# A change to a kernel

A Trainium2 kernel in raw Bass. Each change is traced through the code before it is run; then its result is given, and at the end why.

## The inputs

From the reference program:

~~~python
D_MODEL = 1024
BATCH = 1
SEQ = 512
DEPTH = 2
HEAD_DIM = 64
N_DIFF = 4
DIFF_V = 2 * HEAD_DIM
N_FOX = 8
N_SB = 8
N_BRANCH = 3
D_FF = 2816
Q_BLOCK = 128
EPS = 1e-6
SUBLN_EPS = 1e-5
A_QK = N_DIFF * 2 * HEAD_DIM
W_A = N_DIFF * DIFF_V
W_B = N_FOX * HEAD_DIM
W_C = N_SB * HEAD_DIM
IN_SIZES = (A_QK, A_QK, W_A, W_B, W_B, W_B, N_FOX, W_C, W_C, W_C, N_BRANCH * D_MODEL)
N_IN = 9 * 512 + N_FOX + N_BRANCH * D_MODEL
kernel_name = "hybrid_diff_fox_stickbreak_macaron"
_drawn_inputs = setup_inputs
def setup_inputs(seed: int = 0) -> dict:
    key = jax.random.key(seed)
    ks = jax.random.split(key, 24)
    f32 = jnp.float32
    def nrm(k, shape, fan_in):
        return jax.random.normal(k, shape, f32) * fan_in ** -0.5
    def gain(k, shape):
        return 1.0 + 0.05 * jax.random.normal(k, shape, f32)
    return {
        "x": jax.random.normal(ks[0], (BATCH, SEQ, D_MODEL), f32),
        "ffn1_norm": gain(ks[1], (DEPTH, D_MODEL)),
        "ffn1_w1": nrm(ks[2], (DEPTH, D_MODEL, D_FF), D_MODEL),
        "ffn1_w3": nrm(ks[3], (DEPTH, D_MODEL, D_FF), D_MODEL),
        "ffn1_w2": nrm(ks[4], (DEPTH, D_FF, D_MODEL), D_FF),
        "mix_norm": gain(ks[5], (DEPTH, D_MODEL)),
        "w_in": nrm(ks[6], (DEPTH, D_MODEL, N_IN), D_MODEL),
        "forget_bias": jax.random.uniform(ks[7], (DEPTH, N_FOX), f32, 1.0, 4.0),
        "diff_lq1": 0.1 * jax.random.normal(ks[8], (DEPTH, HEAD_DIM), f32),
        "diff_lk1": 0.1 * jax.random.normal(ks[9], (DEPTH, HEAD_DIM), f32),
        "diff_lq2": 0.1 * jax.random.normal(ks[10], (DEPTH, HEAD_DIM), f32),
        "diff_lk2": 0.1 * jax.random.normal(ks[11], (DEPTH, HEAD_DIM), f32),
        "diff_subln": gain(ks[12], (DEPTH, DIFF_V)),
        "proj_a": nrm(ks[13], (DEPTH, W_A, D_MODEL), W_A),
        "proj_b": nrm(ks[14], (DEPTH, W_B, D_MODEL), W_B),
        "proj_c": nrm(ks[15], (DEPTH, W_C, D_MODEL), W_C),
        "w_out": nrm(ks[16], (DEPTH, D_MODEL, D_MODEL), D_MODEL),
        "ffn2_norm": gain(ks[17], (DEPTH, D_MODEL)),
        "ffn2_w1": nrm(ks[18], (DEPTH, D_MODEL, D_FF), D_MODEL),
        "ffn2_w3": nrm(ks[19], (DEPTH, D_MODEL, D_FF), D_MODEL),
        "ffn2_w2": nrm(ks[20], (DEPTH, D_FF, D_MODEL), D_FF),
        "final_norm": gain(ks[21], (D_MODEL,)),
    }
def setup_inputs(seed=0):
    import zlib
    import numpy as np
    out = dict(_drawn_inputs(seed))
    spreads = {}
    factors = {'diff_lq1': 3.531, 'diff_lk2': 3.203}
    for name, (base, spread) in spreads.items():
        noise = np.random.default_rng([zlib.crc32(name.encode()), seed]).standard_normal(out[name].shape)
        drawn = base * np.exp(spread * noise) if base else spread * noise
        out[name] = __import__('jax').numpy.asarray(drawn.astype(out[name].dtype))
    for name, factor in factors.items():
        out[name] = (out[name] * factor).astype(out[name].dtype)
    return out
~~~

## The kernel

This version passes the check below. Parts that the changes do not touch are left out, as marked.

~~~python
from contextlib import ExitStack, contextmanager
import math
import numpy as np
import concourse.bass as bass
from concourse import mybir
F32 = mybir.dt.float32
F32R = mybir.dt.float32r
BF16 = mybir.dt.bfloat16
F16 = mybir.dt.float16
ACT = mybir.ActivationFunctionType
ALU = mybir.AluOpType
AX_X = mybir.AxisListType.X
P = 128
D_MODEL, SEQ, DEPTH, D_FF = 1024, 512, 2, 2816
# ... lines 15 to 19 left out
NQ = SEQ // P
# ... lines 21 to 30 left out
W2_UNITS = 3
DOWN_UNITS = W2_UNITS * ND
PAIR_UNITS = 2 * W2_UNITS
FFN_UNITS = UP_UNITS + DOWN_UNITS
HEAD_UNITS = 9
TAIL_UNITS = 9
MIXER_UNITS = HEAD_UNITS * NT + TAIL_UNITS * ND // 2 + ND
LAYER_UNITS = 2 * FFN_UNITS + MIXER_UNITS
N_UNITS = DEPTH * LAYER_UNITS
PLAIN = 3
HALF = SEQ // 2
PIECES = 7
assert UP_UNITS % RAWS == 0 and 2 * PLAIN % SLOTS == 0 and MIXER_UNITS % SLOTS == 2
Q_OFF = [P * (NQ * (NQ + 1) - (i + 1) * (i + 2)) // 2 for i in range(NQ)]
K_OFF = [P * (j * NQ - j * (j - 1) // 2) for j in range(NQ)]
TRI = P * NQ * (NQ + 1) // 2
PT_OFF, PT_SIZE = K_OFF, TRI
V_COLS = 3 * 2 * SEQ
GAINS = 3 * DEPTH + 1
P_GAIN = 0
P_SUBLN = P_GAIN + GAINS * ND
P_FB = P_SUBLN + DEPTH
P_WF = P_FB + DEPTH * N_FOX
P_LAM = P_WF + DEPTH * ND * N_FOX
P_END = P_LAM + 4 * DEPTH
C_IDENT, C_ONES, C_SEL = 0, P, 2 * P
C_ADD = C_SEL + N_FOX + N_DIFF
C_MASK = C_ADD + N_FOX + N_DIFF
C_EPS = C_MASK + 4
C_END = C_EPS + 2
# ... lines 61 to 66 stand in the diff
LATE = tuple(range(PLAIN, NF, 2))
GROUPS = (LATE[:4], LATE[4:8])
PLAIN_DOWN = (0, 1, *range(2, NF - 2, 2), *LATE[8:-1], NF - 2, NF - 1)
N_PLAIN = len(PLAIN_DOWN)
FIRST_PLACE = 3 * UNIT // 4
LAST_SLOT = 3
LAST_PLACES = (6, 0, 1, 2, 3, 0, 1)
LAST_RIGHT = 2
LEFT_FIRST, LEFT_AHEAD = 4, 5
assert N_PLAIN + 2 * 4 == NF and 2 * N_PLAIN == 3 * UNIT + 4
LANDINGS = tuple(DEPTH * (2 * (UP_UNITS // RAWS + DOWN_UNITS // RAWS) + HEAD_UNITS * NT // SLOTS + TAIL_UNITS // SLOTS
                              + (TAIL_UNITS * (ND // 2 - 1) + RAWS - 1 - k) // RAWS + (ND + SLOTS - 1 - k) // SLOTS)
                 for k in range(SLOTS))
ALIBI_L, ALIBI_R = 4 * N_FOX, 5 * N_FOX
STORES = (0, 2, 4, 6, 8)
ROW_BANKS = (3, 0, 1, 5)
IDLE_PRODUCTS = 14
def lam_init(layer):
    return 0.8 - 0.6 * math.exp(-0.3 * layer)
class Steps:
    def __init__(self):
        self.n = 0
    def next(self, n=1):
        self.n += n
        return self.n
class Counts:
    def __init__(self, eng, sems):
        self.eng = eng
        self.reg, self.more, self.base = {}, {}, {}
        for s in sems:
# ... lines 97 to 114 left out
            self.more[s] = 0
            self.base[s] = None
    def read(self):
        for s in self.reg:
            self.base[s] = None
    @contextmanager
    def turns(self, first, last):
        self.fold()
        with self.eng.Fori(first, last) as i:
            self.read()
            yield i
            self.fold()
        self.read()
def trunk(nc, x, stream, params, const, const_r, const_b, out):
    ctx = ExitStack()
    with ctx:
        def sb(name, cols, dt=F32):
            return ctx.enter_context(nc.sbuf_tensor(name, [P, cols], dt))
        def sb_two(name, cols):
            with nc.sbuf_tensor(name + "_whole", [P, cols], F32) as values:
                pass
            return values, sb(name, cols, F32R)
        def o_at(branch, t, part):
            return ((2 * branch + part) * NT + t) * SEQ
        QK = o_at(3, 0, 0)
        PT_HI = QK + QK_TILES * SEQ
        PT_LO = PT_HI + PT_SIZE
        AREA = PT_LO + PT_SIZE + 2 * P
        assert AREA >= NF * 2 * SEQ
        M_HI, M_LO, SPARE = QK, QK + ND * SEQ, QK + 2 * ND * SEQ
        h = sb("h", ND * SEQ)
# ... lines 146 to 165 stand in the diff
        bias = v_area_whole[:, 2 * SEQ:3 * SEQ]
        forget_y, forget_soft, forget_neg = (v_area_whole[:, 3 * SEQ + k * NT * N_FOX:3 * SEQ + (k + 1) * NT * N_FOX]
                                             for k in range(3))
        forget_tokens, run = (v_area_whole[:, k * SEQ:(k + 1) * SEQ] for k in (4, 5))
        run_rounded = v_area[:, 0:SEQ]
        before_b, causal_w = masks[:, 0:NQ * P], masks[:, MASK_ZEROS:]
        ident, ones = (cst[:, c:c + P] for c in (C_IDENT, C_ONES))
        def g_hi(f):
            return area[:, f * 2 * SEQ:f * 2 * SEQ + SEQ]
        def g_lo(f):
            return area[:, f * 2 * SEQ + SEQ:(f + 1) * 2 * SEQ]
        def half(hd):
            return slice(hd * HEAD, (hd + 1) * HEAD)
        def qk_tile(n):
            return area[:, QK + n * SEQ:QK + (n + 1) * SEQ]
        def q_twice(branch, hd):
            return qk_tile(branch % 2 * 8 + hd)
        def k_both(branch, hd):
            return qk_tile(branch % 2 * 8 + 2 + hd)
        def q_rest(branch, hd):
            return qk_tile(16 + hd if branch == 2 else branch * 8 + 4 + hd)
        def k_bias(branch, hd):
            return qk_tile(branch * 8 + 6 + hd)
        def val(branch, part):
            at = (2 * branch + part) * SEQ
            return v_area[:, at:at + SEQ]
        def val_block(t, branch, part, j):
            at = o_at(branch, t, part) + j * P
            return area[:, at:at + P]
        def val_parts(t, j, part):
            at = j * P + part * HEAD
            return area[:, o_at(1, t, 0):o_at(3, t, 0)].rearrange("p (b n) -> p b n", n=NT * SEQ)[:, :, at:at + HEAD]
        def val_banks(before):
            return (0, AUX, 1, 0) if before else (0, OB, 1, AUX)
        def tile(k):
            return scratch[:, k * SEQ:(k + 1) * SEQ]
# ... lines 202 to 205 left out
        def tokens(piece, k):
            if piece == FIRST:
                return token_half(k, 0)
            return token_half(k + 4, 0) if piece == SECOND_LATE else token_half(k + 4, 1)
        ACROSS, TURNED, ALL = range(3)
        SUMS_AT = (NF - 1) * 2 * SEQ
        def token_sum(which, k, tail=False):
            parts = []
            for part in range(2):
                m = (which * 2 + part) * 4 + k
                if m < V_COLS // HALF:
                    parts.append(v_area[:, m * HALF:(m + 1) * HALF])
                elif m < 23 or tail:
                    at = SUMS_AT + (m - V_COLS // HALF) * HALF if m < 23 else SPARE
                    parts.append(area[:, at:at + HALF])
                else:
                    parts.append(scratch_r[:, 6 * SEQ:6 * SEQ + HALF])
            return parts
        def whole(which, k, tail=False):
# ... lines 225 to 228 left out
            return area_whole[:, at:at + HALF]
        DIFF, SCALED, SECOND, OWN, LAST = range(5)
        DOWN = 2
        def hidden_half(group, k, right):
            f, at = GROUPS[group][k], right * HALF
            return g_hi(f)[:, at:at + HALF], g_lo(f)[:, at:at + HALF]
        def hidden_whole(group, k, right):
            at = GROUPS[group][k] * 2 * SEQ + SEQ + right * HALF
            return area_whole[:, at:at + HALF]
        def hidden_sum(which, k):
            at, last_two = k * HALF, (ND - 2) * SEQ + k * HALF
            if which == SECOND:
                return hidden_half(0, k, 1)
            if which == DIFF:
                return v_area[:, at:at + HALF], v_area[:, 4 * HALF + at:4 * HALF + at + HALF]
            if which == OWN:
                return v_area[:, 8 * HALF + at:8 * HALF + at + HALF], u_lo[:, last_two:last_two + HALF]
            return u_hi[:, last_two:last_two + HALF], area[:, NF * 2 * SEQ + at:NF * 2 * SEQ + at + HALF]
        def hidden_sum_whole(which, k):
            at, last_two = k * HALF, (ND - 2) * SEQ + k * HALF
            if which == SECOND:
                return hidden_whole(0, k, 1)
            if which == DIFF:
                return v_area_whole[:, 4 * HALF + at:4 * HALF + at + HALF]
            if which == OWN:
                return u_lo_whole[:, last_two:last_two + HALF]
            return area_whole[:, NF * 2 * SEQ + at:NF * 2 * SEQ + at + HALF]
        def down_banks(s):
            return ((6, 7, 3, 2), (5, 4, 0, 1))[s]
        def place(n):
            return (n + FIRST_PLACE) % PIECES
        def half_bank(b):
            return ps[:, b, 0:HALF]
        def banks(s):
# ... lines 263 to 270 stand in the diff
            k, b = divmod(m, 3)
            at = first_values_at(k)
            if n % 3 or b:
                return w[:, at + b * P:at + (b + n) * P]
            return w[:, at:at + n // 3 * FIRST_COLS].rearrange("p (k c) -> p k c", c=FIRST_COLS)[:, :, 0:VALUE_COLS]
        def forget_columns(w, k, n):
            at = first_values_at(k)
            return w[:, at:at + n * FIRST_COLS].rearrange("p (k c) -> p k c", c=FIRST_COLS)[:, :, VALUE_COLS:]
        def raw_values(slot_of, b, n):
            raw = w_raw[:, (slot_of * UNIT + b) * P:(slot_of * UNIT + b + n) * P]
            return raw if n % 3 else raw.rearrange("p (k c) -> p k c", c=VALUE_COLS)
        def raw_piece(unit, part):
            at = unit * UNIT * P + part * SEQ
            return w_raw[:, at:at + SEQ]
        def raws(pair):
            return 2 * pair, 2 * pair + 1
        def third_place(tail):
            if tail == DOWN:
                return tile(6)
            return area_whole[:, SPARE + HALF:SPARE + HALF + SEQ] if tail else tile(4)
        def piece_source(n, units, tail=False):
            if n == 2:
                return third_place(tail)
            which, part = ((0, 0), (1, 0), None, (0, 1), (0, 0), (0, 1), (1, 1))[n]
            return raw_piece(units[which], part)
        TURNS = (3, 6, 0, 1, 2, 7, 4, 5)
        def turn_banks(n):
            return [TURNS[(3 * n + k) % 8] for k in range(3)]
        def tail_raws(p, n, count=2):
            return tuple((9 * (p - 1) + 2 * n + k) % RAWS for k in range(count))
        def gate_tile(s):
# ... lines 302 to 312 left out
        def first_square(d):
            return (tile(4), tile(6), square_home, rstd[:])[d % 4]
        prob = [scratch[:, 2 * SEQ:2 * SEQ + TRI], scratch[:, 2 * SEQ + TRI:2 * SEQ + 2 * TRI]]
        acc = tile(7)
        acc_hi, acc_lo = (w[:, W_COLS - SEQ:W_COLS] for w in (w_hi, w_lo))
# ... lines 318 to 320 left out
        def row_result(a, b):
            at = ND * HALF + (2 * a + b) * SEQ
            return scratch[:, at:at + SEQ]
        mean_log, row_rstd = stat[:, 0:2], stat[:, 2:4]
        token_rstd = lam[:, 12:12 + NQ]
# ... lines 326 to 328 left out
        ps = ctx.enter_context(nc.psum_tensor("ps", [P, 8, SEQ], F32))
# ... lines 330 to 344 left out
        w_hi_set = sem("w_hi_set")
        w_set = sem("w_set")
# ... lines 347 to 355 left out
        u_hi_set = sem("u_hi_set")
# ... lines 357 to 420 left out
        def _(sp):
# ... lines 422 to 425 left out
            counts = Counts(sp, [w_set])
# ... lines 427 to 433 left out
            sp.dma_start(cst[:], const).then_inc(cst_landed, 16)
            load(2, 2)
            sp.dma_start(scratch[:, 0:ROUNDED * P], const_r).then_inc(small_landed, 16)
            sp.dma_start(scratch[:, 1024:1024 + SEQ], const_b).then_inc(small_landed, 16)
# ... lines 438 to 440 left out
            def load_next(unit, k):
                sp.wait_ge(w_set, counts.next(w_set))
# ... lines 443 to 447 left out
            def up_loads(base, order):
# ... lines 449 to 452 left out
                def pair_loads(unit, k):
                    sp.wait_ge(w_set, counts.next(w_set, PIECES))
# ... lines 455 to 460 left out
            def down_loads(base, final=False):
                load_next(base + 4, 0)
                load_next(base + 5, 1)
                for n in range(ND // 2):
# ... lines 465 to 468 left out
                    sp.wait_ge(w_set, counts.next(w_set, PIECES))
                    load_at(at, other)
                    load_at(at + 1, other + 1)
                    if n == ND // 2 - 1:
                        counts.skip(w_set)
# ... lines 474 to 477 left out
            def tail_loads(base):
                def pieces_made():
                    sp.wait_ge(w_set, counts.next(w_set, PIECES))
# ... lines 481 to 512 left out
            for first, end in zip(STORES, STORES[1:]):
                at = slice(first * HALF, end * HALF)
                sp.wait_ge(y_set, end)
                sp.dma_start(out[:, at], scratch[:, at]).then_inc(stored, 16)
# ... lines 517 to 525 left out
        def _(pool):
            pool.memset(area[:, 0:SEQ].bitcast(F32), 0.0).then_inc(warm_set, 1)
            pool.memset(masks[:, P:MASK_ZEROS + (NQ - 1) * P], 0.0).then_inc(zeros_set, 1)
# ... lines 529 to 532 left out
                pool.memset(q_rest(2, 1)[half(0), :].bitcast(F32), 0.0).then_inc(pads_set, 1)
        @block.tensor
        def _(pe):
            c = Counts(pe, [acc_lo_set, g_part_set, snap_set, w_set, u_set, acc_set, rstd_set, hid_set, g_set, h_set, staged,
                            rows_set, alibi_set, qk_set, v_set, token_rstd_set, max_set, prob_set, pt_set, o_sq, o_rstd, o_norm,
                            o_whole_set, o_set, tail_read, m_set, pads_set])
            def three(dst, hi, lo, x_hi, x_lo, start, stop, **kw):
                pe.matmul(dst, hi, x_hi, start=start, stop=False, **kw)
                pe.matmul(dst, hi, x_lo, start=False, stop=False, **kw)
                return pe.matmul(dst, lo, x_hi, start=False, stop=stop, **kw)
            def u(k):
                return u_hi[:, k * SEQ:(k + 1) * SEQ], u_lo[:, k * SEQ:(k + 1) * SEQ]
            def u_unit(bank, k, part=(0, UNIT), first=False):
                if part[0] == 0:
                    pe.wait_ge(w_set, c.next(w_set))
                for b in range(*part):
                    if first:
                        pe.wait_ge(u_set, c.next(u_set))
                    last = three(ps[:, bank, :], slot(w_hi, k, b), slot(w_lo, k, b), *u(b),
                                 start=b == 0, stop=b == UNIT - 1)
                return last
            def whole_sum_of_squares():
                pe.wait_ge(acc_set, c.next(acc_set, ND))
                pe.matmul(ps[:, 7, :], ones, acc, start=True, stop=True).then_inc(ms_set, 1)
            def sum_of_squares():
                c.skip(acc_set, ND)
                pe.wait_ge(acc_lo_set, c.next(acc_lo_set))
                pe.matmul(ps[:, 7, :], ones_r[:], acc_hi, start=True, stop=False)
                pe.matmul(ps[:, 7, :], ones_r[:], acc_lo, start=False, stop=True).then_inc(ms_set, 1)
            def product(n, dst, x, start, at_place=None):
# ... lines 563 to 570 stand in the diff
                pair(banks(s), first)
            def pair(of, first=False, tail=False):
                both, late, across = (half_bank(b) for b in of)
                product(0, both, lambda k: tokens(FIRST, k), True)
                if first:
                    pe.wait_ge(u_set, c.next(u_set, 4))
                product(1, across, lambda k: token_sum(ACROSS, k, tail), True)
                pe.wait_ge(snap_set, c.next(snap_set))
                if first:
                    pe.wait_ge(u_set, c.next(u_set, 4))
                product(2, both, lambda k: token_sum(TURNED, k, tail), False)
                product(3, late, lambda k: tokens(SECOND_LATE, k), True)
                pe.wait_ge(snap_set, c.next(snap_set, 2))
                if first:
                    pe.wait_ge(u_set, c.next(u_set, 8))
                product(4, both, lambda k: token_half(k, 1), False)
                product(5, across, lambda k: tokens(BOTH_LATE, k), False)
                pe.wait_ge(snap_set, c.next(snap_set))
                product(6, both, lambda k: token_sum(ALL, k, tail), False)
            def plain_down(k, of, first):
                pe.wait_ge(w_set, c.next(w_set))
                for b in range(4 if k == LAST_SLOT else UNIT):
                    d, m = divmod(k * UNIT + b, N_PLAIN)
                    if first and d == 0:
                        pe.wait_ge(g_set, c.peek(g_set, m + 1))
                    f = PLAIN_DOWN[m]
                    last = three(ps[:, of[d], :], slot(w_hi, k, b), slot(w_lo, k, b), g_hi(f), g_lo(f),
                                 start=m == 0, stop=m == N_PLAIN - 1, skip_group_check=True)
                last.then_inc(unit_done, 1)
            def down_pair(n):
# ... lines 601 to 631 left out
            def last_plain(k, b, right):
# ... lines 633 to 635 left out
                return three(half_bank(bank), slot(w_hi, k, b), slot(w_lo, k, b), g_hi(f)[:, at], g_lo(f)[:, at],
                             start=m == 0, stop=m == N_PLAIN - 1, skip_group_check=True)
            def last_down_pair():
# ... lines 639 to 645 left out
                pe.wait_ge(w_set, c.next(w_set))
                for b in range(N_PLAIN - UNIT):
                    f = PLAIN_DOWN[UNIT + b]
                    three(first, slot(w_hi, 1, b), slot(w_lo, 1, b), g_hi(f), g_lo(f), start=False,
                          stop=UNIT + b == N_PLAIN - 1, skip_group_check=True)
# ... lines 651 to 654 left out
                c.skip(w_set)
# ... lines 656 to 662 left out
                c.skip(w_set)
# ... lines 664 to 702 left out
            def ffn(order, first=False, final=False):
                c.skip(w_set, order.index(0))
                u_unit(0, 0, first=True).then_inc(unit_done, 1)
                c.skip(w_set, order.index(1) - order.index(0) - 1)
                if first:
                    pe.wait_ge(first_half_set, 1)
                    for b in range(UNIT // 2):
                        three(ps[:, 1, :], slot(w_hi, 1, b), slot(w_lo, 1, b), *u(b), start=b == 0, stop=False)
                    pe.wait_ge(w_set, c.next(w_set))
# ... lines 712 to 715 left out
                c.skip(w_set, 1 - order.index(1))
# ... lines 717 to 748 left out
            def scores(branch, hd):
# ... lines 750 to 753 left out
                elif branch == 0:
                    pe.wait_ge(max_set, c.next(max_set, NQ))
                score_products((q_twice(branch, hd), q_rest(branch, hd)), (k_both(branch, hd), k_bias(branch, hd)))
            def turn_probs(buf):
                for i in range(NQ):
# ... lines 759 to 763 left out
            def turn_rstd():
                pe.wait_ge(rstd_set, c.next(rstd_set))
                for j in range(NQ):
                    last = pe.transpose(ps[:, SB0, j * P:(j + 1) * P], rstd[:, j * P:(j + 1) * P], ident)
                last.then_inc(rstd_turned, 1)
            def value_steps(begin, end, before):
                for n in range(begin, end):
# ... lines 771 to 780 left out
                    if n in (0, 4, 10):
                        pe.wait_ge(w_set, c.next(w_set))
                    b = 2 * UNIT + 3 * k if k < 3 else 3 * k - UNIT
                    begin_at, n_cols = (b * P, VALUE_COLS) if before else (first_values_at(k), FIRST_COLS)
                    of, dst = slice(begin_at, begin_at + n_cols), ps[:, val_banks(before)[j], 0:n_cols]
                    pe.matmul(dst, x_hi, w_hi[:, of], start=k == 0, stop=False)
                    pe.matmul(dst, x_lo, w_hi[:, of], start=False, stop=False)
                    last = pe.matmul(dst, x_hi, w_lo[:, of], start=False, stop=k == UNIT - 1)
# ... lines 789 to 792 left out
            def weighted_products(parts):
# ... lines 794 to 796 left out
                for j, part in steps:
                    if part == 0:
                        pe.wait_ge(pt_set, c.next(pt_set))
                    n = (NQ - j) * P
                    v, at = parts(j)[part]
                    last = pe.matmul(ps[:, OB, SEQ - n:SEQ], v, area[:, at + PT_OFF[j]:at + PT_OFF[j] + n],
# ... lines 803 to 829 left out
            def rest_of_tile(t, unit, known=1):
# ... lines 831 to 841 left out
                c.skip(max_set, NQ)
            def heads(t, before, layer=0):
# ... lines 844 to 893 left out
                c.skip(max_set, 2 * NQ)
# ... lines 895 to 913 left out
            def branch_product(k0, b0, of, n, k):
                branch, b = TAIL_ORDER[n], b0 + n * NT + k
                s, b = (k0 + b // UNIT) % SLOTS, b % UNIT
                if b == 0:
                    pe.wait_ge(w_set, c.next(w_set))
                o_hi, o_lo = (area[:, o_at(branch, k, part):o_at(branch, k + 1, part)] for part in range(2))
                last = three(ps[:, of[n], :], slot(w_hi, s, b), slot(w_lo, s, b), o_hi, o_lo,
# ... lines 921 to 929 left out
            def tail():
# ... lines 931 to 961 left out
                def out_blocks(d, blocks):
                    for b in blocks:
                        if d == 0:
                            pe.wait_ge(m_set, c.next(m_set))
                        last = three(ps[:, 4 + d % 2, :], slot(w_hi, d % SLOTS, b), slot(w_lo, d % SLOTS, b),
                                     area[:, M_HI + b * SEQ:M_HI + (b + 1) * SEQ],
                                     area[:, M_LO + b * SEQ:M_LO + (b + 1) * SEQ], start=b == 0, stop=b == UNIT - 1)
                    return last
                for d in range(ND):
                    pe.wait_ge(h_set, c.next(h_set))
                    pe.wait_ge(w_set, c.next(w_set))
# ... lines 973 to 975 left out
            for _n in range(IDLE_PRODUCTS):
                pe.matmul(ps[:, 7, :], area[:, 0:P], area[:, 0:SEQ], start=True, stop=True)
# ... lines 978 to 998 left out
        def keys(part, j):
            return area[:, part + PT_OFF[j]:part + PT_OFF[j] + (NQ - j) * P]
# ... lines 1001 to 1005 left out
        def _(act):
# ... lines 1007 to 1011 left out
            def hi(dst, src):
                return act.activation(dst, src, ACT.Copy)
            def split(k, after=1, raw=None, blocks=UNIT):
# ... lines 1015 to 1018 left out
                hi(w_hi[:, k * UNIT * P:(k * UNIT + blocks) * P], w_raw[:, raw * UNIT * P:(raw * UNIT + blocks) * P]
                   ).then_inc(w_hi_set, 1)
            def values_split():
                act.wait_ge(unit_done, c.next(unit_done))
                act.wait_ge(landed[0], c.next(landed[0], 16))
                hi(w_hi[:, SLOTS * UNIT * P:(SLOTS * UNIT + 1) * P], w_raw[:, 0:P])
                hi(w_hi[:, P:UNIT * P], w_raw[:, P:UNIT * P]).then_inc(w_hi_set, 1)
# ... lines 1026 to 1043 left out
            def norm(first=False):
# ... lines 1045 to 1047 left out
                act.activation(rstd[:], ps[:, 7, :], ACT.Ln, bias=cst[:, C_EPS:C_EPS + 1],
                               scale=1.0 / D_MODEL).then_inc(act_done, 1)
                act.wait_ge(act_done, c.next(act_done))
                act.activation(rstd[:], rstd[:], ACT.Exp, scale=-0.5).then_inc(rstd_set, 1)
# ... lines 1052 to 1054 left out
            def hidden_hi(at):
                act.wait_ge(hid_set, c.next(hid_set))
                hi(area[:, bass.ds(at, SEQ)], area_whole[:, bass.ds(at + SEQ, SEQ)]).then_inc(g_hi_set, 1)
# ... lines 1058 to 1072 left out
            def piece_hi(n, units, tail=False, at_place=None):
# ... lines 1074 to 1078 left out
                hi(piece(w_hi, n if at_place is None else at_place), piece_source(n, units, tail)).then_inc(w_hi_set, 1)
            def snap(s, n, of=None):
                to = (gate_half(s, 0), up_half(s, 0), gate_half(s, 1), up_half(s, 1))[n]
                act.activation(to, half_bank((of or banks(s))[2 if n == 1 else 0]), ACT.Copy).then_inc(snap_set, 1)
# ... lines 1083 to 1144 left out
            def down_hi(n, at, gain, final, to_mixer):
# ... lines 1146 to 1149 left out
                def down_snap(m):
                    to = (gate_half(s, 0), up_half(s, 1), gate_half(s, 1), up_half(s, 0))[m]
                    act.activation(to, half_bank(down_banks(s)[3 if m == 1 else 2]), ACT.Copy).then_inc(snap_set, 1)
# ... lines 1153 to 1189 left out
                if last and to_mixer:
                    act.wait_ge(unit_done, c.next(unit_done, 2))
                    act.wait_ge(landed[2], c.next(landed[2], 16))
                    hi(first_values(w_hi, 0, 6), raw_values(2, 0, 6))
# ... lines 1194 to 1199 left out
            def ffn(gain, final=False, first=False, to_mixer=False):
# ... lines 1201 to 1224 left out
                if first:
                    act.wait_ge(lam_mm, 1)
                    act.activation(lam[:, 4:8], ps[:, 6, 0:2 * DEPTH], ACT.Exp).then_inc(lam_out, 1)
# ... lines 1228 to 1263 left out
            def first_units(layer):
                squares_hi()
                hi(first_values(w_hi, 6, 2), raw_values(2, 6, 2))
                hi(forget_columns(w_hi, 0, 2), wf_source(layer, 0, 2)).then_inc(w_hi_set, 1)
# ... lines 1268 to 1270 left out
                hi(first_values(w_hi, 8, 1), raw_values(0, 0, 1))
                hi(first_values(w_hi, 9, 6), raw_values(0, 1, 6))
                hi(first_values(w_hi, 15, 1), raw_values(0, 7, 1))
                hi(forget_columns(w_hi, 2, 1), wf_source(layer, 2, 1))
                hi(forget_columns(w_hi, 3, 2), wf_source(layer, 3, 2)).then_inc(w_hi_set, 1)
# ... lines 1276 to 1278 left out
                hi(first_values(w_hi, 16, 2), raw_values(1, 0, 2))
                hi(first_values(w_hi, 18, 6), raw_values(1, 2, 6))
                hi(forget_columns(w_hi, 5, 3), wf_source(layer, 5, 3)).then_inc(w_hi_set, 1)
# ... lines 1282 to 1295 left out
            def key_bias(branch):
                if branch == 1:
                    act.wait_ge(forget_in, c.next(forget_in))
                for hd in range(2):
                    o = half(1 - hd)
                    act.activation(k_bias(branch, hd)[o, :], (bias if branch else base)[o, :], ACT.Identity,
                                   bias=cst[o, C_MASK + 3:C_MASK + 4], scale=cst[o, C_MASK + 2:C_MASK + 3])
# ... lines 1303 to 1320 left out
            def turned_hi(j):
                if j == 0:
                    act.wait_ge(probs_turned, c.next(probs_turned))
                hi(keys(PT_HI, j), ps[:, SB0 + j, 0:(NQ - j) * P]).then_inc(pt_hi_set, 1)
# ... lines 1325 to 1340 left out
            def output_hi(branch, t):
                at = o_at(branch, t, 0)
                if branch == 0:
                    act.wait_ge(o_norm, c.next(o_norm))
                    hi(area[:, bass.ds(at, SEQ)], tile(7)).then_inc(o_hi_set, 1)
                else:
                    act.wait_ge(o_whole_set, c.next(o_whole_set, 2))
                    hi(area[:, bass.ds(at, SEQ)], o_whole[:]).then_inc(o_hi_set, 1)
# ... lines 1349 to 1355 left out
            def output_rstd(bank=AUX):
                act.wait_ge(o_ms, c.next(o_ms))
                act.activation(tile(7), ps[:, bank, :], ACT.Ln, bias=cst[:, C_EPS + 1:C_EPS + 2],
# ... lines 1359 to 1460 left out
            def mixer(layer, gain):
# ... lines 1462 to 1480 left out
                def mixed_hi(d, m):
                    act.wait_ge(m_mid, c.next(m_mid))
                    hi(area[:, M_HI + d * SEQ:M_HI + (d + 1) * SEQ], m).then_inc(m_hi_set, 1)
# ... lines 1484 to 1601 left out
            hi(w_hi[:, 0:SEQ], w_raw[:, 0:SEQ]).then_inc(w_hi_set, 1)
            hi(w_hi[:, SEQ:2 * SEQ], w_raw[:, SEQ:2 * SEQ]).then_inc(w_hi_set, 1)
# ... lines 1604 to 1608 left out
            for at in (UNIT * P, UNIT * P + SEQ):
                hi(w_hi[:, at:at + SEQ], w_raw[:, at:at + SEQ]).then_inc(w_hi_set, 1)
# ... lines 1611 to 1620 left out
            hi(causal_w[:, (NQ - 1) * P:], scratch[:, R_CAUSAL * P:(R_CAUSAL + 1) * P])
            hi(before_b[:, 0:P], scratch[:, R_BEFORE * P:(R_BEFORE + 1) * P])
            hi(before_b[:, P:P + 1], ident[:, 0:1])
            hi(ones_r[:], scratch[:, R_ONES * P:(R_ONES + 1) * P])
            hi(base[:], scratch[:, 1024:1024 + SEQ]).then_inc(const_set, 1)
# ... lines 1626 to 1636 left out
            def root(to, between, mean, n):
                act.wait_ge(last_ms, n)
                act.activation(between, mean, ACT.Ln, bias=cst[:, C_EPS:C_EPS + 1], scale=1.0 / D_MODEL).then_inc(act_done, 1)
                act.wait_ge(act_done, c.next(act_done))
                act.activation(to, between, ACT.Exp, scale=-0.5).then_inc(last_rstd, 1)
            last_square(0)
            left = rstd[:, token_side(0)]
# ... lines 1644 to 1654 left out
        def _(dve):
            c = Counts(dve, [acc_hi_set, w_hi_set, w_set, sum_set, snap_set, unit_done, vec_done, h_set, sq_set, acc_set, u_hi_set,
# ... lines 1657 to 1660 left out
            def lo(dst, src, hi_part):
                return dve.tensor_tensor(dst, src, hi_part.bitcast(F32), ALU.subtract)
            def split(k, raw=None, blocks=UNIT):
# ... lines 1664 to 1666 left out
                lo(w_lo[:, at], w_raw[:, raw * UNIT * P:(raw * UNIT + blocks) * P], w_hi[:, at]).then_inc(w_set, 1)
                c.skip(w_set)
            def values_split():
                dve.wait_ge(w_hi_set, c.next(w_hi_set))
                own = slice(SLOTS * UNIT * P, (SLOTS * UNIT + 1) * P)
                lo(w_lo[:, own], w_raw[:, 0:P], w_hi[:, own])
                lo(w_lo[:, P:UNIT * P], w_raw[:, P:UNIT * P], w_hi[:, P:UNIT * P]).then_inc(w_set, 1)
                c.skip(w_set)
# ... lines 1675 to 1683 left out
            def squares_lo():
                dve.wait_ge(acc_hi_set, c.next(acc_hi_set))
                lo(acc_lo, acc, acc_hi).then_inc(acc_lo_set, 1)
# ... lines 1687 to 1692 left out
            def halved(at, bank):
                dve.tensor_tensor(tile(4), ps[:, bank, :], rstd[:], ALU.mult).then_inc(vec_done, 1)
# ... lines 1695 to 1700 left out
            def plain_gate(f):
                dve.wait_ge(unit_done, c.next(unit_done))
                dve.tensor_tensor(plain_tile(f), ps[:, 2 * f, :], rstd[:], ALU.mult).then_inc(gate_in, 1)
            def plain_up(f):
# ... lines 1705 to 1707 left out
                dve.tensor_tensor(area_whole[:, at:at + SEQ], plain_tile(f), ps[:, 2 * f + 1, :], ALU.mult
                                  ).then_inc(hid_set, 1)
            def hidden_lo(at, n=1):
                dve.wait_ge(g_hi_set, c.next(g_hi_set, n))
                late_lo(at)
            def late_lo(at):
                lo(area[:, bass.ds(at + SEQ, SEQ)], area_whole[:, bass.ds(at + SEQ, SEQ)], area[:, bass.ds(at, SEQ)]
                   ).then_inc(g_set, 1)
            def across(k, gain, tail=False):
                dve.wait_ge(u_hi_set, c.next(u_hi_set))
                dve.scalar_tensor_tensor(whole(DIFF, k, tail), h_half(k, 0), times(gain), whole(SCALED, k, tail),
                                         ALU.mult, ALU.subtract).then_inc(sum_set, 1)
                c.skip(sum_set)
            def second(k, gain, tail=False):
                dve.scalar_tensor_tensor(whole(SECOND, k, tail), h_half(k + 4, 1), times(gain), whole(SCALED, k, tail),
                                         ALU.mult, ALU.add).then_inc(sum_set, 1)
                c.skip(sum_set)
            def turned_sum(k, gain, tail=False):
                dve.wait_ge(sum_set, c.peek(sum_set, -3))
                dve.scalar_tensor_tensor(whole(OWN, k, tail), h_half(k, 0), times(gain), whole(SECOND, k, tail),
                                         ALU.mult, ALU.subtract).then_inc(sum_set, 1)
                c.skip(sum_set)
            def all_sum(k, gain, tail=False):
                dve.wait_ge(sum_set, c.peek(sum_set, -3))
                dve.scalar_tensor_tensor(whole(LAST, k, tail), h_half(k + 4, 0), times(gain), whole(OWN, k, tail),
                                         ALU.mult, ALU.add).then_inc(sum_set, 1)
                c.skip(sum_set)
            def sum_lo(parts, which, k, tail=False):
                dve.wait_ge(u_hi_set, c.next(u_hi_set))
                lo(parts[1], whole(which, k, tail), parts[0]).then_inc(u_set, 1)
# ... lines 1738 to 1744 stand in the diff
                r = raw_piece(units[0], 0)
                dve.tensor_tensor(r, raw_piece(units[1], 0), r, ALU.subtract).then_inc(sum_set, 1)
                c.skip(sum_set)
            def across_sum(units):
                dve.wait_ge(sum_set, c.value(sum_set))
                r = raw_piece(units[1], 0)
                dve.tensor_tensor(r, raw_piece(units[1], 1), r, ALU.subtract).then_inc(sum_set, 1)
                c.skip(sum_set)
            def third_sum(units, tail=False):
                dve.tensor_tensor(third_place(tail), raw_piece(units[0], 0), raw_piece(units[1], 1), ALU.subtract
                                  ).then_inc(sum_set, 1)
                c.skip(sum_set)
            def all_four(units, tail=False):
                dve.wait_ge(w_set, c.value(w_set))
                r = raw_piece(units[0], 1)
                dve.tensor_tensor(r, r, third_place(tail), ALU.add).then_inc(sum_set, 1)
                c.skip(sum_set)
            def gate_first(s):
                dve.wait_ge(unit_done, c.next(unit_done, 4))
                dve.wait_ge(snap_set, c.next(snap_set))
                dve.tensor_tensor(gate_half(s, 0), half_bank(banks(s)[1]), gate_half(s, 0), ALU.add).then_inc(vec_done, 1)
                c.skip(vec_done)
            def up_second(s):
                dve.wait_ge(snap_set, c.next(snap_set, 3))
                dve.tensor_tensor(up_half(s, 0), up_half(s, 0), up_half(s, 1), ALU.add).then_inc(vec_done, 1)
                c.skip(vec_done)
            def gate_second(s):
                dve.wait_ge(unit_done, c.next(unit_done, 2))
                dve.tensor_tensor(gate_half(s, 1), half_bank(banks(s)[2]), gate_half(s, 1), ALU.add).then_inc(vec_done, 1)
                c.skip(vec_done)
            def gate_norm(s):
                dve.wait_ge(vec_done, c.value(vec_done))
                dve.tensor_tensor(gate_tile(s), gate_tile(s), rstd[:], ALU.mult).then_inc(gate_in, 1)
            def hidden_first(s, at):
                dve.wait_ge(unit_done, c.next(unit_done))
                dve.wait_ge(gate_out, c.next(gate_out))
                dve.tensor_tensor(area_whole[:, bass.ds(at + SEQ, HALF)], gate_half(s, 0), half_bank(banks(s)[0]),
                                  ALU.mult)
            def hidden_second(s, at):
                dve.tensor_tensor(area_whole[:, bass.ds(at + (SEQ + HALF), HALF)], gate_half(s, 1),
# ... lines 1785 to 1826 left out
            def hidden_sum_lo(which, k):
                hi_part, lo_part = hidden_sum(which, k)
                lo(lo_part, hidden_sum_whole(which, k), hi_part).then_inc(g_part_set, 1)
# ... lines 1830 to 1855 left out
            def hidden_parts(which):
                dve.wait_ge(sum_set, c.value(sum_set))
                for k in range(4):
                    if which == FIRST:
                        hi_half, lo_half = hidden_half(0, k, 0)
                        lo(lo_half, hidden_whole(0, k, 0), hi_half).then_inc(g_part_set, 1)
                    else:
                        f = GROUPS[1][k]
                        at = f * 2 * SEQ + SEQ
                        lo(g_lo(f), area_whole[:, at:at + SEQ], g_hi(f)).then_inc(g_part_set, 1)
            def add_products(s, right, at):
# ... lines 1867 to 1873 left out
                dve.tensor_tensor(values, values, rstd[:], ALU.mult).then_inc(vec_done, 1)
# ... lines 1875 to 1947 left out
            def lambdas():
                dve.wait_ge(lam_out, 1)
                for layer in range(DEPTH):
                    e = 4 + 2 * layer
                    value, weight = lam[:, layer:layer + 1], lam[:, 2 + layer:3 + layer]
                    dve.tensor_tensor(value, lam[:, e + 1:e + 2], lam[:, e:e + 1], ALU.subtract).then_inc(vec_done, 1)
# ... lines 1954 to 2039 left out
            def values_rest(m, n, slot_of, b):
                lo(first_values(w_lo, m, n), raw_values(slot_of, b, n), first_values(w_hi, m, n))
            def forget_columns_rest(layer, k, n):
                return lo(forget_columns(w_lo, k, n), wf_source(layer, k, n), forget_columns(w_hi, k, n))
            def first_units(layer):
# ... lines 2045 to 2047 left out
                forget_columns_rest(layer, 0, 2).then_inc(w_set, 1)
                c.skip(w_set)
# ... lines 2050 to 2056 left out
                forget_columns_rest(layer, 3, 2).then_inc(w_set, 1)
                c.skip(w_set)
# ... lines 2059 to 2063 left out
                forget_columns_rest(layer, 5, 3).then_inc(w_set, 1)
                c.skip(w_set)
# ... lines 2066 to 2074 left out
            def forget_run(layer):
                dve.wait_ge(forget_turned, layer + 1)
                nothing = masks[:, P + 1:P + 2].broadcast_to([P, SEQ])
                dve.tensor_tensor_scan(run, ps[:, 1, :], nothing, 0.0, ALU.add, ALU.add).then_inc(forget_in, 1)
            def mask(k):
                return cst[:, C_MASK + k:C_MASK + k + 1]
# ... lines 2081 to 2088 left out
            def take(k, bank, scale, first=False):
# ... lines 2090 to 2092 left out
                dve.scalar_tensor_tensor(tile(k), ps[:, bank, :], scale, rstd[:], ALU.mult, ALU.mult).then_inc(staged, 1)
            def qk_lo(branch, which, k):
                dve.wait_ge(qk_hi_set, c.next(qk_hi_set))
                for hd in range(2):
                    src = tile(k)[half(hd), :]
                    if which == 0:
                        last = lo(q_rest(branch, hd)[half(hd), :], src, q_twice(branch, hd)[half(hd), :])
                    else:
                        last = lo(k_both(branch, hd)[half(1 - hd), :], src, k_both(branch, hd)[half(hd), :])
                last.then_inc(qk_set, 1)
                c.skip(qk_set)
            def rows(head, branch, hd):
                o = half(1 - hd)
                dve.tensor_scalar(q_rest(branch, hd)[o, :], (bias if branch else base)[o, :], cst[o, bass.ds(head + C_SEL, 1)],
                                  cst[o, bass.ds(head + C_ADD, 1)], ALU.mult, ALU.add
                                  ).then_inc(rows_set if branch else alibi_set, 1)
            def block_max(buf, i):
                dve.wait_ge(score_set, scored.next())
                dve.tensor_tensor_reduce(query_block(buf, i), ps[:, SB0 + i, 0:(i + 1) * P],
                                         causal_w[:, (NQ - 1 - i) * P:], -1.0, FAR, ALU.add, ALU.min,
# ... lines 2113 to 2120 left out
            def share_out_all(buf):
                dve.wait_ge(exp_set, c.next(exp_set, NQ))
                dve.reciprocal(inverses(buf), totals(buf)).then_inc(vec_done, 1)
                dve.wait_ge(vec_done, c.next(vec_done))
                for i in range(NQ):
                    q = query_block(buf, i)
                    dve.tensor_scalar(q, q, inverse(buf, i), None, ALU.mult).then_inc(vec_done, 1)
                c.skip(vec_done, NQ)
            def differences(layer):
                dve.wait_ge(vec_done, c.peek(vec_done, 0))
                dve.wait_ge(exp_set, c.next(exp_set, NQ))
                dve.reciprocal(inverses(1), totals(1)).then_inc(vec_done, 1)
                dve.wait_ge(vec_done, c.next(vec_done))
                dve.tensor_scalar(inverses(1), inverses(1), lam[:, bass.ds(layer, 1)], None, ALU.mult).then_inc(vec_done, 1)
                dve.wait_ge(vec_done, c.next(vec_done))
                for i in range(NQ):
                    dve.scalar_tensor_tensor(query_block(0, i), query_block(1, i), inverse(1, i),
                                             query_block(0, i), ALU.mult, ALU.add).then_inc(prob_set, 1)
            def turned_lo(j):
                dve.wait_ge(pt_hi_set, c.next(pt_hi_set))
                lo(keys(PT_LO, j), ps[:, SB0 + j, 0:(NQ - j) * P], keys(PT_HI, j)).then_inc(pt_set, 1)
# ... lines 2142 to 2155 left out
            def output_square_lo():
                dve.wait_ge(o_sq_hi_set, c.next(o_sq_hi_set))
                lo(o_sq_lo, tile(7), o_sq_hi).then_inc(o_sq, 1)
# ... lines 2159 to 2173 left out
            def output_normed(layer):
                dve.wait_ge(o_rstd, c.next(o_rstd))
                dve.scalar_tensor_tensor(tile(7), ps[:, OB, :], lam[:, bass.ds(layer + 2, 1)], tile(7),
                                         ALU.mult, ALU.mult).then_inc(o_norm, 1)
            def output_lo(branch, t):
                rounded, rest = (area[:, o_at(branch, t, part):o_at(branch, t + 1, part)] for part in range(2))
# ... lines 2180 to 2184 left out
                lo(rest, src, rounded).then_inc(o_set, 1)
# ... lines 2186 to 2334 left out
            def gate(k, d=1):
                dve.wait_ge(unit_done, c.next(unit_done))
                dve.tensor_tensor(first_gate(k, d), ps[:, k, :], rstd[:], ALU.mult).then_inc(tail_read, 1)
# ... lines 2338 to 2350 left out
            def mixed_lo(d, at, before):
                dve.wait_ge(m_hi_set, before + d + 1)
                lo(area[:, M_LO + d * SEQ:M_LO + (d + 1) * SEQ], tile(at), area[:, M_HI + d * SEQ:M_HI + (d + 1) * SEQ]
                   ).then_inc(m_set, 1)
            def gate_sums(p, n):
# ... lines 2356 to 2362 left out
                dve.tensor_tensor(up_half(n, 0), of[0], rstd[:, 0:HALF], ALU.mult).then_inc(tail_read, 1)
                c.skip(tail_read)
                dve.tensor_tensor(tile(2 * n), tile(2 * n), rstd[:], ALU.mult).then_inc(gate_in, 1)
                dve.tensor_tensor(up_half(n, 1), up_half(n, 1), rstd[:, HALF:SEQ], ALU.mult).then_inc(gate_in, 1)
# ... lines 2367 to 2544 left out
            lo(w_lo[:, 0:SEQ], w_raw[:, 0:SEQ], w_hi[:, 0:SEQ]).then_inc(w_set, 1)
            c.skip(w_set)
            dve.wait_ge(w_hi_set, c.next(w_hi_set))
            lo(w_lo[:, SEQ:2 * SEQ], w_raw[:, SEQ:2 * SEQ], w_hi[:, SEQ:2 * SEQ])
# ... lines 2549 to 2552 left out
            for at in (UNIT * P, UNIT * P + SEQ):
                dve.wait_ge(w_hi_set, c.next(w_hi_set))
                lo(w_lo[:, at:at + SEQ], w_raw[:, at:at + SEQ], w_hi[:, at:at + SEQ]
                   ).then_inc(first_half_set if at == UNIT * P else w_set, 1)
            c.skip(w_set)
# ... lines 2558 to 2567 left out
            def last_half(right):
                side = h[:, end + right * HALF:end + (right + 1) * HALF]
                dve.wait_ge(unit_done, c.next(unit_done))
                dve.tensor_tensor(tile(4)[:, token_side(right)], half_bank(LAST_RIGHT if right else last_bank),
                                  rstd[:, token_side(right)], ALU.mult).then_inc(last_in, 1)
# ... lines 2573 to 2575 left out
            def result(d):
                dve.wait_ge(gained_set, d + 1)
                dve.tensor_tensor(scratch[:, d * HALF:(d + 1) * HALF], u_lo_whole[:, d * SEQ:d * SEQ + HALF],
                                  rstd[:, token_side(0)], ALU.mult).then_inc(y_set, 1)
# ... lines 2580 to 2591 left out
def constants():
    k, q = np.arange(P)[:, None], np.arange(P)[None, :]
    c = np.zeros((P, C_END), np.float32)
# ... lines 2595 to 2624 left out
    def columns(w, at, n=1):
# ... lines 2626 to 2693 left out
~~~

## The check

Each version is built for the chip and then run in the instruction-level simulator with its race detector on. The run must end, and the outputs must be finite and agree with the reference within bounds. A version can fail by a data race, a semaphore race, a deadlock, NaN or inf, wrong values, a read of memory that it has not written, or a refusal by the build. The simulator fills memory that was never written with NaN and refuses most reads of bytes that still belong to an earlier tile.

## Change 1, to the kernel above

~~~diff
--- before.py
+++ after.py
@@ -61,6 +61,7 @@
 VALUE_COLS = 3 * P
 FIRST_COLS = VALUE_COLS + N_FOX
 W_COLS = PIECES * SEQ + 2 * N_FOX
+LO_SHIFT = 16
 R_CAUSAL, R_BEFORE, R_ONES, ROUNDED = 0, 1, 2, 3
 MASK_ZEROS = P + 2
 TAIL_ORDER = (1, 2, 0)
@@ -146,20 +147,20 @@
         u_hi = sb("u_hi", ND * SEQ, F32R)
         u_lo_whole, u_lo = sb_two("u_lo", ND * SEQ)
         w_raw = sb("w_raw", RAWS * UNIT * P)
+        rstd = sb("rstd", SEQ)
+        v_area_whole, v_area = sb_two("v_area", V_COLS)
+        scratch, scratch_r = sb_two("scratch", 8 * SEQ)
+        area_whole, area = sb_two("area", AREA)
+        masks = sb("masks", MASK_ZEROS + NQ * P, BF16)
+        lam = sb("lam", 16)
+        sb("gap1", 8)
         w_hi = sb("w_hi", W_COLS, F32R)
         par = sb("par", P_END)
         stat = sb("stat", 24)
         w_lo_whole, w_lo = sb_two("w_lo", W_COLS)
-        cst = sb("cst", C_END)
-        masks = sb("masks", MASK_ZEROS + NQ * P, BF16)
-        sb("gap1", 8)
-        rstd = sb("rstd", SEQ)
-        area_whole, area = sb_two("area", AREA)
-        v_area_whole, v_area = sb_two("v_area", V_COLS)
-        scratch, scratch_r = sb_two("scratch", 8 * SEQ)
         base = sb("base", SEQ, F16)
         ones_r = sb("ones_r", P, F32R)
-        lam = sb("lam", 16)
+        cst = sb("cst", C_END)
         o_rest = w_raw[:, SLOTS * UNIT * P:SLOTS * UNIT * P + SEQ]
         o_whole = w_raw[:, SLOTS * UNIT * P + SEQ:RAWS * UNIT * P]
         square_home = w_lo_whole[:, (PIECES - 1) * SEQ:PIECES * SEQ]
@@ -263,8 +264,8 @@
             return 3 * s, 3 * s + 1, 3 * s + 2
         def h_half(d, right):
             return h[:, d * SEQ + right * HALF:d * SEQ + right * HALF + HALF]
-        def piece(w, k):
-            return w[:, k * SEQ:(k + 1) * SEQ]
+        def piece(w, k, shift=0):
+            return w[:, k * SEQ + shift:(k + 1) * SEQ + shift]
         def first_values_at(k):
             return 2 * UNIT * P + k * FIRST_COLS if k < 3 else (k - 3) * FIRST_COLS
         def first_values(w, m, n):
@@ -563,8 +564,8 @@
                 pe.wait_ge(w_set, c.next(w_set))
                 for k in range(4):
                     at = (n if at_place is None else at_place) * SEQ + k * P
-                    last = three(dst, w_hi[:, at:at + P], w_lo[:, at:at + P], *x(k), start=start and k == 0,
-                                 stop=k == 3, skip_group_check=True)
+                    last = three(dst, w_hi[:, at:at + P], w_lo[:, at + LO_SHIFT:at + LO_SHIFT + P], *x(k),
+                                 start=start and k == 0, stop=k == 3, skip_group_check=True)
                 last.then_inc(unit_done, 1)
             def hidden_pair(s, first=False):
                 pe.wait_ge(hid_set, c.next(hid_set, 2 if first else 1))
@@ -1738,7 +1739,7 @@
             def piece_lo(n, units, tail=False, at_place=None):
                 dve.wait_ge(w_hi_set, c.next(w_hi_set))
                 to = n if at_place is None else at_place
-                lo(piece(w_lo, to), piece_source(n, units, tail), piece(w_hi, to)).then_inc(w_set, 1)
+                lo(piece(w_lo, to, LO_SHIFT), piece_source(n, units, tail), piece(w_hi, to)).then_inc(w_set, 1)
                 c.skip(w_set)
             def first_sum(units):
                 dve.wait_ge(w_set, c.value(w_set))
~~~

### Trace

1. The diff, hunk by hunk.
- Hunk 1 adds `LO_SHIFT = 16`.
- Hunk 2 reorders the SBUF allocations `rstd`, `v_area`, `scratch`, `area`, `masks`, `lam`, `gap1`, `w_hi`, `par`, `stat`, `w_lo`, `base`, `ones_r`, `cst`. No size changes.
- Hunk 3 gives `piece` a `shift` argument, default 0.
- Hunk 4 makes `product` read `w_lo` at `at + 16`; `w_hi` is unshifted.
- Hunk 5 makes `piece_lo` write `w_lo` piece `to` at +16. No semaphore or PSUM bank changes.

2. Bounds. `W_COLS = 7*512 + 2*8 = 3600`. Piece 0 is written at [16, 528), piece 3 at [1552, 2064), piece 6 at [3088, 3600). In `product`, n=6, k=3 gives at = 3456 and reads [3472, 3600). Both end exactly at 3600. The shift is 64 bytes, a multiple of the 4-byte element.

3. Writer and reader agree? `piece_lo` writes [512n+16, 512n+528); the four blocks of `product` cover the same range, and element j pairs with `w_hi` element 512n+j on both sides. `product` waits `w_set`, which `piece_lo` increments. In steady state each piece is written before it is read.

4. Reallocation. The set of tensors is the same, so only padding can move the total. `sb_two` frees `_whole` and allocates the F32R twin at once, so the aliasing holds at any position. Byte sizes: `masks` (130+512)*2 = 1284, `lam` 64, `gap1` 32. If packed tightly, `w_hi` starts 1380 bytes on, a multiple of 4, the alignment the Trainium skill, SBUF — State Buffer, requires for fp32. Slices are by name.

5. Neighbouring pieces. Shifted piece n spills into [512(n+1), 512(n+1)+16). Among shifted users that range belongs to piece n itself, since piece n+1 begins at 512(n+1)+16. Inside a run of pairs nothing overlaps. The question is at the edges, with users that stay unshifted.

6. Unshifted users of `w_lo` include `split` and `slot` (blocks of `k*UNIT*P`, UNIT = 8 by the `UNIT * P + SEQ` loops, so slots [0,1024), [1024,2048), [2048,3072)), `first_values`, `acc_lo` = [3088, 3600), `square_home` = [3072, 3584), and the start-up `lo` lines on [0, 2048).

7. Plain slot to pair. The ffn starts with `2*PLAIN` = 6 plain units in slots 0,1,2,0,1,2, read by `u_unit`. Pieces 0,1 lie in slot 0, 2,3 in slot 1, 4,5 in slot 2. `piece_hi` writes unshifted piece n once its own slot is free (the waits that order this are left out); `piece_lo` waits only `w_hi_set`. Shifted piece 1 is [528, 1040): it reaches 16 columns into slot 1, block 0. Its chain of waits needs only slot 0 freed in the passing layout. Is slot 1 still being read? Only if a wait on ScalarE up to `piece_hi(1)`, or an earlier wait on VectorE, covers the unit in slot 1 is the write ordered; the pair products follow all six plain units on TensorE, so the splits of pieces run ahead of them. Piece 3 likewise reaches [2048, 2064) in slot 2.

8. Down pair. `FIRST_PLACE = 6`, so `place(n)` runs 6,0,1,2,3,4,5. `N_PLAIN` = 14, 28 blocks: slots 0 to 2 and four blocks of slot 3, [3072, 3584), which is place 6. `plain_down` reads these unshifted. `LAST_PLACES = (6,0,1,2,3,0,1)` stays out of slot 2, which the last pair keeps for plain blocks; shifted place 3 writes [2048, 2064) of that slot's block 0. Place 1 spills into slot 1, which `last_down_pair` reads with `slot(w_lo, 1, b)`.

9. Pair to plain. After pairs, `split(k)` writes slot k unshifted, once the pieces inside slot k are done by `unit_done`. Writing slot 1 at [1024, 1040) overwrites the tail of shifted piece 1, and slot 3 at [3072, 3088) overwrites the tail of piece 5. With order 6,0,1,...,5, the earlier piece is finished before the later one, except place 6, which is used first and piece 5 last: a refill of slot 3 after place 6 is freed hits piece 5's tail, while `product` may still read it. Shifted place 6 rewritten for the next pair does not overlap.

10. `square_home` [3072, 3584), written as `first_square(2)` through `w_lo_whole`, now also overlaps shifted piece 5's last 16 columns. `acc_lo` overlaps shifted piece 6 as it overlapped most of piece 6 before. The ordering lines are left out.

11. Weighing. Bounds, alignment and space close. The shift makes pieces 1, 3, 5 cross into a neighbouring slot that the printed waits (`w_hi_set` alone in `piece_lo`) do not cover; VectorE writes bytes TensorE reads in `u_unit` or `plain_down`, with order tuned to unshifted ranges. Such a pair with no semaphore edge should be flagged at the first plain-to-pair transition, before wrong values reach the output. The forecast is a data race; a pass needs coarse waits in the omitted lines.

Verdict before the run: it fails with a data race (chance of passing: 30 in 100).

### Result

The version failed with a data race.

~~~text
RaceCondition: Single-core race (core 0)
WRITE(w_lo) without proper synchronization with prior op READ(w_lo) which is PE instruction #115, but this WRITE is only synchronized with PE instructions through #112.
Prior Instruction I-1212 :  PE Matmult out=[dt.float32@ps_set+2048:[[4096, 128], [1, 512]]] in=[dt.float32r@u_hi_set:[[4096, 128], [1, 512]], dt.float32r@w_lo_set+1024:[[3600, 128], [1, 128]]] start_tensor_calc=False stop_tensor_calc=False tile_size=(128, 128) tile_position=(0, 0) 
Current Instruction I-23924 : DVE TensorTensor wait:S[w_hi_set]>=10 out=[dt.float32r@w_lo_set+528:[[3600, 128], [1, 512]]] in=[dt.float32@w_raw_set+3072:[[4096, 128], [1, 512]], dt.float32@w_hi_set+512:[[3600, 128], [1, 512]]] op=AluOpType.subtract  update:S[w_set]++1
~~~

## Why change 1 failed

Another version passed the same check. Against the failing version:

~~~diff
--- before.py
+++ after.py
@@ -61,7 +61,6 @@
 VALUE_COLS = 3 * P
 FIRST_COLS = VALUE_COLS + N_FOX
 W_COLS = PIECES * SEQ + 2 * N_FOX
-LO_SHIFT = 16
 R_CAUSAL, R_BEFORE, R_ONES, ROUNDED = 0, 1, 2, 3
 MASK_ZEROS = P + 2
 TAIL_ORDER = (1, 2, 0)
@@ -157,6 +156,7 @@
         w_hi = sb("w_hi", W_COLS, F32R)
         par = sb("par", P_END)
         stat = sb("stat", 24)
+        sb("gap2", 8)
         w_lo_whole, w_lo = sb_two("w_lo", W_COLS)
         base = sb("base", SEQ, F16)
         ones_r = sb("ones_r", P, F32R)
@@ -264,8 +264,8 @@
             return 3 * s, 3 * s + 1, 3 * s + 2
         def h_half(d, right):
             return h[:, d * SEQ + right * HALF:d * SEQ + right * HALF + HALF]
-        def piece(w, k, shift=0):
-            return w[:, k * SEQ + shift:(k + 1) * SEQ + shift]
+        def piece(w, k):
+            return w[:, k * SEQ:(k + 1) * SEQ]
         def first_values_at(k):
             return 2 * UNIT * P + k * FIRST_COLS if k < 3 else (k - 3) * FIRST_COLS
         def first_values(w, m, n):
@@ -564,8 +564,8 @@
                 pe.wait_ge(w_set, c.next(w_set))
                 for k in range(4):
                     at = (n if at_place is None else at_place) * SEQ + k * P
-                    last = three(dst, w_hi[:, at:at + P], w_lo[:, at + LO_SHIFT:at + LO_SHIFT + P], *x(k),
-                                 start=start and k == 0, stop=k == 3, skip_group_check=True)
+                    last = three(dst, w_hi[:, at:at + P], w_lo[:, at:at + P], *x(k), start=start and k == 0,
+                                 stop=k == 3, skip_group_check=True)
                 last.then_inc(unit_done, 1)
             def hidden_pair(s, first=False):
                 pe.wait_ge(hid_set, c.next(hid_set, 2 if first else 1))
@@ -1739,7 +1739,7 @@
             def piece_lo(n, units, tail=False, at_place=None):
                 dve.wait_ge(w_hi_set, c.next(w_hi_set))
                 to = n if at_place is None else at_place
-                lo(piece(w_lo, to, LO_SHIFT), piece_source(n, units, tail), piece(w_hi, to)).then_inc(w_set, 1)
+                lo(piece(w_lo, to), piece_source(n, units, tail), piece(w_hi, to)).then_inc(w_set, 1)
                 c.skip(w_set)
             def first_sum(units):
                 dve.wait_ge(w_set, c.value(w_set))
~~~

`LO_SHIFT = 16` moves `piece(w_lo, to, LO_SHIFT)` across a slot boundary. For piece 1, `piece_lo` writes [528, 1040), matching `w_lo_set+528` with 512 columns. The plain units still read `w_lo` unshifted through `slot(w_lo, k, b)`. I-1212 reads [1024, 1152), slot 1 block 0, into `ps_set+2048`, which is bank 4. By its operands it is `pe.matmul(dst, lo, x_hi, ...)` in `three`, likely of the fifth plain unit. The overlap is [1024, 1040).

The write carries only `w_hi_set>=10`. By the message, that chain reaches PE #112, while the read is #115. #112 is likely the end of the unit that last used slot 0. In the passing kernel piece 1 is [512, 1024), inside slot 0, so that same wait protected it.

The rule comes from the message: a write by one engine must be synchronized with every earlier read of its bytes by another engine. The repair drops the constant and the `shift` argument and unshifts `product` and `piece_lo`. It also adds `sb("gap2", 8)` before `w_lo`, which pads the allocation and changes no column range inside `w_lo`. The overlap disappears, so this is a cure.

The Trainium skill, Trainium Architecture — The Big Picture, says engines order only through semaphores and that unsynced access is a real hazard. On a chip the matmul could therefore read 16 columns of the wrong low-order weight parts (not run).

The trace in hindsight. Step 7 decided it: piece 1 at [528, 1040) enters slot 1 block 0, and `piece_lo` waits only on `w_hi_set`. Step 7 rested on the left-out waits ahead of `piece_hi` and on inferred values UNIT = 8 and three slots. The message settles the doubt: the chain stops at PE #112, short of the read at #115, and `w_lo_set+1024` fits slot 1. Steps 8 to 10 named further overlaps: [2048, 2064), [3072, 3088) and `square_home`. They rested on left-out ordering lines and were not run, because the check stopped earlier. The passing version has none of them, since its pieces are unshifted.

To carry over. When one view of a buffer is shifted while other users of the same buffer keep their old ranges, recompute each shifted range against the old slot boundaries. Where a range crosses one, check that the writer's wait chain also covers the last reader of the neighbouring slot.
